# A change to a kernel

A Trainium2 kernel in Tile for eight cores. Each change is traced through the code before it is run; then its result is given, and at the end why.

## The inputs

From the reference program:

~~~python
D_MODEL = 1024
BATCH = 1
SEQ = 512
DEPTH = 1
ATTN_HEADS = 8
ATTN_HEAD_DIM = 64
ATTN_WIDTH = ATTN_HEADS * ATTN_HEAD_DIM
GMLP_GROUPS = 8
GMLP_GROUP_DIM = 64
GMLP_WIDTH = GMLP_GROUPS * GMLP_GROUP_DIM
MIX_WIDTH = ATTN_WIDTH + GMLP_WIDTH
IN_COLS = 3 * ATTN_WIDTH + 2 * GMLP_WIDTH
Q_BLOCK = 128
GMLP_CHUNK = 128
PEER_HEADS = 8
PEER_N_KEYS = 128
PEER_N_EXPERTS = PEER_N_KEYS * PEER_N_KEYS
PEER_QUERY_DIM = 256
PEER_HALF = PEER_QUERY_DIM // 2
PEER_TOPK = 16
PEER_TOKEN_BLOCK = 128
PLE_DIM = 256
LN_EPS = 1e-5
DEEPNORM_ALPHA = (2.0 * DEPTH) ** 0.25
DEEPNORM_BETA = (8.0 * DEPTH) ** -0.25
kernel_name = "hybrid_sb_attn_gmlp_peer_deepnorm"
_drawn_inputs = setup_float32
def setup_float32(seed: int = 0) -> dict:
    key = jax.random.key(0)
    ks = jax.random.split(key, 24)
    f32 = jnp.float32
    n = lambda k, shape, s: jax.random.normal(k, shape, f32) * s
    L = DEPTH
    return {
        "x": n(ks[0], (BATCH, SEQ, D_MODEL), 1.0),
        "p": n(ks[1], (DEPTH, BATCH, SEQ, PLE_DIM), 1.0),
        "w_in": n(ks[2], (L, D_MODEL, IN_COLS), D_MODEL ** -0.5),
        "attn_out_g": 1.0 + n(ks[3], (L, ATTN_WIDTH), 0.05),
        "gmlp_vn_g": 1.0 + n(ks[4], (L, GMLP_WIDTH), 0.05),
        "gmlp_vn_b": n(ks[5], (L, GMLP_WIDTH), 0.02),
        "gmlp_ws": n(ks[6], (L, GMLP_GROUPS, GMLP_CHUNK, GMLP_CHUNK), GMLP_CHUNK ** -0.5),
        "gmlp_bs": 1.0 + n(ks[7], (L, GMLP_GROUPS, GMLP_CHUNK), 0.1),
        "gmlp_out_g": 1.0 + n(ks[8], (L, GMLP_WIDTH), 0.05),
        "w_out": n(ks[9], (L, MIX_WIDTH, D_MODEL), MIX_WIDTH ** -0.5 * DEEPNORM_BETA),
        "ln1_g": 1.0 + n(ks[10], (L, D_MODEL), 0.05),
        "ln1_b": n(ks[11], (L, D_MODEL), 0.02),
        "peer_wq": n(ks[12], (L, D_MODEL, PEER_HEADS * PEER_QUERY_DIM), D_MODEL ** -0.5),
        "peer_subkeys": n(ks[13], (L, PEER_HEADS, 2, PEER_N_KEYS, PEER_HALF), PEER_HALF ** -0.5),
        "peer_u": n(ks[14], (L, PEER_N_EXPERTS, D_MODEL), D_MODEL ** -0.5),
        "peer_v": n(ks[15], (L, PEER_N_EXPERTS, D_MODEL), DEEPNORM_BETA),
        "ln2_g": 1.0 + n(ks[16], (L, D_MODEL), 0.05),
        "ln2_b": n(ks[17], (L, D_MODEL), 0.02),
        "ple_wproj": n(ks[18], (L, PLE_DIM, D_MODEL), PLE_DIM ** -0.5 * DEEPNORM_BETA),
        "ple_wgate": n(ks[19], (L, D_MODEL, D_MODEL), D_MODEL ** -0.5),
        "ple_bgate": n(ks[20], (L, D_MODEL), 0.02),
        "ln3_g": 1.0 + n(ks[21], (L, D_MODEL), 0.05),
        "ln3_b": n(ks[22], (L, D_MODEL), 0.02),
    }
def setup_float32(seed=0):
    import zlib
    import numpy as np
    out = dict(_drawn_inputs(seed))
    spreads = {}
    factors = {'gmlp_vn_b': 3.793, 'ln2_b': 2.969, 'ple_bgate': 29.207, 'ln3_b': 2.835}
    for name, (base, spread) in spreads.items():
        noise = np.random.default_rng([zlib.crc32(name.encode()), seed]).standard_normal(out[name].shape)
        drawn = base * np.exp(spread * noise) if base else spread * noise
        out[name] = __import__('jax').numpy.asarray(drawn.astype(out[name].dtype))
    for name, factor in factors.items():
        out[name] = (out[name] * factor).astype(out[name].dtype)
    return out
def setup_inputs():
    return {k: jnp.asarray(v).astype(jnp.bfloat16) for k, v in setup_float32(0).items()}
~~~

## The kernel

This version passes the check below. Lines that stand in the diff are not repeated here, as marked.

~~~python
from concourse import mybir
import concourse.bass as bass
BF = mybir.dt.bfloat16
F32 = mybir.dt.float32
F16 = mybir.dt.float16
I32 = mybir.dt.int32
ALU = mybir.AluOpType
ACT = mybir.ActivationFunctionType
RG = [list(range(8))]
CORES = ("core_a", "core_b", "hbm")
ALPHA = 2.0 ** 0.25
# ... lines 12 to 18 stand in the diff
        "gmlp_ws": (None, CORES, None, None),
        "gmlp_bs": (None, CORES, None),
        "peer_wq": (None, None, CORES),
        "peer_subkeys": (None, CORES, None, None, None),
        "peer_u": (None, CORES, None),
        "peer_v": (None, CORES, None),
    }
def kernel(tc, ins, outs):
    nc = tc.nc
# ... lines 28 to 34 stand in the diff
    def P(shape, dt, name, tag, bufs):
        return ps.tile(shape, dt, name=name, tag=tag, bufs=bufs)
    def Z(shape, name, dt=F32):
        return P(shape, dt, name, "z", 4)
    def M(shape, name, dt=F32):
        return P(shape, dt, name, "m", 2)
# ... lines 41 to 53 stand in the diff
    gb = T([40, 128], BF, "gb")
    for i, nm in enumerate(("ln1_g", "ln1_b", "ln2_g", "ln2_b")):
        dma(out=gb[i * 8:i * 8 + 8, :], in_=ins[nm][0].rearrange("(k p) -> k p", p=128))
    dma(out=gb[32:40, 0:64], in_=ins["attn_out_g"][0].rearrange("(k p) -> k p", p=64))
    dma(out=gb[32:40, 64:128], in_=ins["gmlp_out_g"][0].rearrange("(k p) -> k p", p=64))
    vng = T([128, 64], BF, "vng")
    vnb = T([128, 64], BF, "vnb")
    dma(out=vng[:], in_=ins["gmlp_vn_g"][0].partition_broadcast(128))
# ... lines 62 to 82 stand in the diff
            r = T([128, 512], BF, "r_" + nm, tag=tag)
# ... lines 84 to 101 stand in the diff
    ntri = T([128, 128], F16, "ntri")
    nc.gpsimd.memset(ntri[:], -1.0)
    nc.gpsimd.affine_select(out=ntri[:], in_=ntri[:], compare_op=ALU.is_ge, fill=0.0, base=0, pattern=[[-1, 128]], channel_multiplier=1)
    none_ = T([128, 128], F16, "none_")
    nc.gpsimd.memset(none_[:], -1.0)
# ... lines 107 to 121 stand in the diff
    nc.gpsimd.memset(epst[:], EPS)
    iotn = T([128, 128], I32, "iotn")
# ... lines 124 to 152 stand in the diff
        nc.vector.tensor_mul(wT[:], pws[:], wmask[:])
        pgb = TP([128, 40], "pgb")
# ... lines 155 to 205 stand in the diff
        nc.vector.tensor_scalar(out=gmv[:], in0=gtot[:], scalar1=1.0 / 512, scalar2=None, op0=ALU.mult)
        gvar = T([128, 4], F32, "gvar")
        nc.vector.tensor_mul(gvar[:], gmv[:, :, 0], gmv[:, :, 0])
        nc.vector.tensor_sub(gvar[:], gmv[:, :, 1], gvar[:])
# ... lines 210 to 308 stand in the diff
        skT = T([128, 2, 128], BF, "skT")
        nc.vector.tensor_copy(skT[:], psk[:])
        wqT = T([128, 2, 8, 128], BF, "wqT", tag="oa0")
        for pp in range(2):
            pq = TP([128, 8, 128], "pq")
# ... lines 314 to 319 stand in the diff
            for kk in range(2):
# ... lines 321 to 333 stand in the diff
        wg3 = ins["ple_wgate"][0].rearrange("(k p) c -> p k c", p=128)
# ... lines 335 to 357 stand in the diff
        nc.vector.tensor_scalar(out=ia[:], in0=ti[:, :, 0, :], scalar1=127, scalar2=7, op0=ALU.bitwise_and, op1=ALU.logical_shift_left)
        nc.vector.tensor_scalar(out=ib[:], in0=ti[:, :, 1, :], scalar1=127, scalar2=None, op0=ALU.bitwise_and)
        mx = T([128, 4], F32, "mx")
        nc.vector.tensor_add(mx[:], top[:, :, 0, 0], top[:, :, 1, 0])
        v1 = T([128, 4, 16], F32, "v1")
        nc.vector.tensor_sub(v1[:], top[:, :, 0, :], mx[:].unsqueeze(2).to_broadcast([128, 4, 16]))
        groups = ((0, 1, 16), (1, 1, 8), (2, 2, 5), (4, 4, 3), (8, 8, 1))
        NC_ = 54
        cand = T([128, 4, NC_], F32, "cand")
        code = T([128, 4, NC_], I32, "code")
        o = 0
        for i0, ni, nj in groups:
            for dst, s1, s2, op in ((cand, v1[:], top[:, :, 1, :], ALU.add), (code, ia[:], ib[:], ALU.bitwise_or)):
                nc.vector.tensor_tensor(
                    out=dst[:, :, o:o + ni * nj].rearrange("p h (i j) -> p h i j", i=ni),
                    in0=s1[:, :, i0:i0 + ni].unsqueeze(3).to_broadcast([128, 4, ni, nj]),
                    in1=s2[:, :, 0:nj].unsqueeze(2).to_broadcast([128, 4, ni, nj]), op=op)
# ... lines 375 to 386 stand in the diff
        key = msk
        nc.vector.scalar_tensor_tensor(
# ... lines 389 to 399 stand in the diff
        nc.vector.tensor_scalar(out=abi[:, :, 1, :], in0=ki, scalar1=127, scalar2=None, op0=ALU.bitwise_and)
        graw = T([128, 4, 16], F32, "graw")
        nc.vector.tensor_scalar(out=graw[:].bitcast(I32), in0=ki, scalar1=-16384, scalar2=None, op0=ALU.bitwise_and)
        gz = T([128, 4], F32, "gz")
        nc.vector.tensor_reduce(out=gz[:], in_=graw[:], axis=mybir.AxisListType.X, op=ALU.add)
        nc.vector.reciprocal(gz[:], gz[:])
        keys = T([64, 4, 2, 3, 16], F16, "keys")
        for u in range(2):
# ... lines 408 to 432 stand in the diff
            def bc(v):
                return kT3[:, v, tt * 16:tt * 16 + 16].unsqueeze(1).to_broadcast([128, 128, 16])
            nc.vector.tensor_tensor(out=oa[:], in0=iorep[:], in1=bc(0), op=ALU.is_equal)
            nc.vector.tensor_tensor(out=ob[:], in0=iorep[:], in1=bc(1), op=ALU.is_equal)
# ... lines 437 to 450 stand in the diff
                    nc.tensor.matmul(pf[dh][:], at[:, a].rearrange("p r t -> p (r t)"), vw[a // 8][:, a % 8, dh * 512:dh * 512 + 512], start=a == 0, stop=a == 15)
# ... lines 452 to 458 stand in the diff
        y2 = T([128, 512], F32, "y2", tag="yy")
# ... lines 460 to 468 stand in the diff
        nc.vector.tensor_add(x2n[:], x2n[:], rows["ln2_b"][:])
        pgt = Z([128, 512], "pgt")
        for dh in range(2):
# ... lines 472 to 480 stand in the diff
        nc.vector.scalar_tensor_tensor(out=y3[:], in0=x2n[:], scalar=ALPHA, in1=tg[:], op0=ALU.mult, op1=ALU.add, accum_out=st3[:, 0:1])
        mv3, rs3 = layer_norm_stats(y3, st3, "3")
# ... lines 483 to 493 stand in the diff
~~~

## The check

Each version is built for the chip and then run in the instruction-level simulator with its race detector on. The run must end, and the outputs must be finite and agree with the reference within bounds. A version can fail by a data race, a semaphore race, a deadlock, NaN or inf, wrong values, a read of memory that it has not written, or a refusal by the build. The simulator fills memory that was never written with NaN and refuses most reads of bytes that still belong to an earlier tile. Tile gives a tile its slot at its first write; tiles of one tag take their slots in the order in which the code first writes them, while other ready work may be reordered; a deadlock over slots is found when the kernel is built.

## Change 1, to the kernel above

~~~diff
--- before.py
+++ after.py
@@ -12,7 +12,6 @@
 EPS = 1e-5
 def input_shard_spec():
     return {
-        "x": (None, CORES, None),
         "p": (None, None, CORES, None),
         "gmlp_vn_g": (None, CORES),
         "gmlp_vn_b": (None, CORES),
@@ -28,7 +27,8 @@
     out = outs[0]
     pid = nc.sync.partition_id()
     with tc.tile_pool(name="sb", bufs=1) as sb, tc.psum_pool(name="ps", bufs=1) as ps:
-        _body(tc, nc, ins, out, pid, sb, ps)
+        with tc.manual_schedule():
+            _body(tc, nc, ins, out, pid, sb, ps)
 def _body(tc, nc, ins, out, pid, sb, ps):
     def T(shape, dt, name, **kw):
         return sb.tile(shape, dt, name=name, **kw)
@@ -41,13 +41,19 @@
     def TP(shape, name, dt=BF):
         return P(shape, dt, name, "tp", 2)
     dma = nc.sync.dma_start
-    x_nat = T([128, 512], BF, "x_nat")
+    from concourse.masks import make_identity
+    idb = T([128, 128], BF, "idb")
+    make_identity(nc, idb[:])
+    warm = T([128, 512], BF, "warm", tag="e1")
+    nc.vector.memset(warm[:], 0.0)
+    nc.scalar.preload_act_table(ACT.Gelu)
+    xf = T([128, 4, 1024], BF, "xf", tag="Fr")
     xs = ins["x"][0]
-    for dh in range(2):
-        dma(out=x_nat[dh * 64:dh * 64 + 64, :], in_=xs[:, dh * 512:dh * 512 + 512])
+    for tt in range(4):
+        dma(out=xf[:, tt, :], in_=xs[tt * 128:tt * 128 + 128, :])
     win = T([128, 8, 8, 64], BF, "win", tag="or")
     w3 = ins["w_in"][0].rearrange("(k p) c -> p k c", p=128)
-    for slot, seg in ((0, 0), (1, 3), (2, 1), (3, 2), (4, 4)):
+    for slot, seg in ((4, 4), (3, 2), (1, 3), (0, 0), (2, 1)):
         dma(out=win[:, :, slot, :], in_=w3[:, :, bass.ds(pid * 64 + seg * 512, 64)])
     wsn = T([128, 128], BF, "wsn")
     dma(out=wsn[:], in_=ins["gmlp_ws"][0, 0])
@@ -62,21 +68,26 @@
     dma(out=vnb[:], in_=ins["gmlp_vn_b"][0].partition_broadcast(128))
     bsr = T([1, 128], BF, "bsr")
     dma(out=bsr[:], in_=ins["gmlp_bs"][0])
-    wor = T([128, 8, 1024], BF, "wor", tag="wor")
-    wo2 = ins["w_out"][0].rearrange("(g s d) c -> g d s c", g=2, s=8)
-    for s in range(0, 8, 2):
-        for g in range(2):
-            dma(out=wor[g * 64:g * 64 + 64, s:s + 2, :], in_=wo2[g, :, s:s + 2, :])
+    x_nat = T([128, 512], BF, "x_nat")
+    for dh in range(2):
+        dma(out=x_nat[dh * 64:dh * 64 + 64, :], in_=xs[bass.ds(pid * 64, 64), dh * 512:dh * 512 + 512])
     skn = T([128, 2, 128], BF, "skn")
     dma(out=skn[:], in_=ins["peer_subkeys"][0, 0].rearrange("p n k -> n p k"))
     wqn = T([128, 8, 256], BF, "wqn", tag="oa1")
     wq3 = ins["peer_wq"][0].rearrange("(k p) c -> p k c", p=128)
-    for s in range(0, 8, 4):
-        dma(out=wqn[:, s:s + 4, :], in_=wq3[:, s:s + 4, :])
+    for k in range(0, 8, 4):
+        dma(out=wqn[:, k:k + 4, :], in_=wq3[:, k:k + 4, :])
+    wor = T([128, 8, 1024], BF, "wor", tag="wor")
+    wo2 = ins["w_out"][0].rearrange("(g s d) c -> g d s c", g=2, s=8)
+    for k in range(0, 8, 2):
+        for g in range(2):
+            dma(out=wor[g * 64:g * 64 + 64, k:k + 2, :], in_=wo2[g, :, k:k + 2, :])
     un = [T([128, 8, 1024], BF, f"un{i}") for i in range(2)]
+    vw = [T([128, 8, 1024], BF, f"vw{i}") for i in range(2)]
     u3 = ins["peer_u"][0].rearrange("(a b) d -> b a d", b=128)
-    for a in range(16):
-        dma(out=un[a // 8][:, a % 8, :], in_=u3[:, a, :])
+    v3 = ins["peer_v"][0].rearrange("(a b) d -> b a d", b=128)
+    for a in range(8):
+        dma(out=un[0][:, a, :], in_=u3[:, a, :])
     rows = {}
     def load_rows(names):
         for nm, tag in names:
@@ -84,18 +95,6 @@
             for dh in range(2):
                 dma(out=r[dh * 64:dh * 64 + 64, :], in_=ins[nm][0, dh * 512:dh * 512 + 512].partition_broadcast(64))
             rows[nm] = r
-    load_rows((("ln1_g", "rg"), ("ln1_b", "rb")))
-    bgr = T([1, 1024], BF, "bgr")
-    dma(out=bgr[:], in_=ins["ple_bgate"][:, :])
-    pn = T([64, 256], BF, "pn")
-    dma(out=pn[:], in_=ins["p"][0, 0])
-    wpj = T([128, 2, 1024], BF, "wpj", tag="ga", bufs=2)
-    dma(out=wpj[:], in_=ins["ple_wproj"][0].rearrange("(k p) c -> p k c", p=128))
-    from concourse.masks import make_identity
-    idb = T([128, 128], BF, "idb")
-    make_identity(nc, idb[:])
-    idh = T([128, 128], F16, "idh")
-    nc.vector.tensor_copy(idh[:], idb[:])
     zneg = T([128, 128], BF, "zneg")
     nc.gpsimd.memset(zneg[:], 0.0)
     nc.gpsimd.affine_select(out=zneg[:], in_=zneg[:], compare_op=ALU.is_gt, fill=-30000.0, base=0, pattern=[[1, 128]], channel_multiplier=-1)
@@ -107,15 +106,8 @@
     wmask = T([128, 128], BF, "wmask")
     nc.gpsimd.memset(wmask[:], 1.0)
     nc.gpsimd.affine_select(out=wmask[:], in_=wmask[:], compare_op=ALU.is_ge, fill=0.0, base=0, pattern=[[1, 128]], channel_multiplier=-1)
-    pairm = T([128, 128], F32, "pairm")
-    for h in range(2):
-        sl = slice(h * 64, h * 64 + 64)
-        for c in range(2):
-            nc.vector.tensor_scalar(out=pairm[sl, c * 64:c * 64 + 64], in0=idb[sl, sl], scalar1=1.0 / 1024, scalar2=None, op0=ALU.mult)
-    sel = T([128, 2], BF, "sel")
-    nc.gpsimd.memset(sel[:], 0.0)
-    nc.gpsimd.memset(sel[0:64, 0:1], 1.0 / 512)
-    nc.gpsimd.memset(sel[64:128, 1:2], 1.0 / 512)
+    onesel = T([128, 1], BF, "onesel")
+    nc.gpsimd.memset(onesel[:], 1.0 / 512)
     ones1 = T([1, 64], BF, "ones1")
     nc.gpsimd.memset(ones1[:], 1.0)
     epst = T([128, 1], F32, "epst")
@@ -124,29 +116,72 @@
     nc.gpsimd.iota(iotn[:], [[1, 128]], base=0, channel_multiplier=0)
     iorep = T([128, 128, 16], F16, "iorep")
     nc.gpsimd.iota(iorep[:], [[1, 128], [0, 16]], base=0, channel_multiplier=0, allow_small_or_imprecise_dtypes=True)
-    warm = T([128, 512], BF, "warm", tag="e1")
-    nc.vector.memset(warm[:], 0.0)
-    xT = [T([128, 8, 4, 64], BF, f"xT{i}", tag=f"gr{i}") for i in range(2)]
+    idh = T([128, 128], F16, "idh")
+    nc.vector.tensor_copy(idh[:], idb[:])
+    pairm = T([128, 128], F32, "pairm")
+    for h in range(2):
+        sl = slice(h * 64, h * 64 + 64)
+        for c in range(2):
+            nc.vector.tensor_scalar(out=pairm[sl, c * 64:c * 64 + 64], in0=idb[sl, sl], scalar1=1.0 / 1024, scalar2=None, op0=ALU.mult)
     stall = T([128, 8, 8], F32, "stall")
-    mixr = T([128, 8, 64], F16, "mixr")
+    mixg = T([128, 8, 64], F16, "mixg")
+    mixa = T([128, 8, 64], F16, "mixa")
     x1A = [T([128, 8, 4, 64], F16, f"x1A{i}") for i in range(2)]
     keyr = T([64, 8, 48], F16, "keyr")
-    with tc.collective(replica_groups=RG, shared_outs=[t[:] for t in xT + [stall, mixr] + x1A + [keyr]], sems=7) as cc:
+    with tc.collective(replica_groups=RG, shared_outs=[t[:] for t in [stall, mixg, mixa] + x1A + [keyr]], sems=6) as cc:
         sems = list(cc.sems)
         def send(dst, src, **kw):
             s = sems.pop(0)
             inc = cc.remote_dma_broadcast_einops(dst, src, remote_sem=s, **kw)
-            cc.wait_inc(s, inc, acquire=[dst])
-        pxt = TP([128, 4, 2, 64], "pxt")
-        for c in range(4):
-            nc.tensor.transpose(pxt[:, c], x_nat[:, c * 128:c * 128 + 128], idb[:])
-        xl = T([128, 2, 4, 64], BF, "xl", tag="xl")
-        for dh in range(2):
-            (nc.vector.tensor_copy if dh == 0 else nc.scalar.copy)(xl[:, dh], pxt[:, :, dh, :])
-            send(xT[dh][:], xl[:, dh], repeat="R p c t -> S p R c t")
+            return lambda: cc.wait_inc(s, inc, acquire=[dst])
         pw = M([128, 512], "pw")
-        for i in range(10):
+        for i in range(6):
             nc.tensor.matmul(pw[:], warm[:, 0:128], warm[:], start=True, stop=True)
+        xT = [T([128, 4, 512], BF, f"xT{i}", tag=f"gr{i}") for i in range(2)]
+        for tt in range(4):
+            px = Z([128, 8, 128], f"px{tt}", BF)
+            for k in range(8):
+                nc.tensor.transpose(px[:, k], xf[:, tt, k * 128:k * 128 + 128], idb[:])
+            for i in range(2):
+                eng = nc.vector.tensor_copy if (tt + i) % 2 == 0 else nc.scalar.copy
+                eng(xT[i][:, :, tt * 128:tt * 128 + 128], px[:, i * 4:i * 4 + 4])
+        psV = M([128, 4, 128], "psV")
+        for tt in range(4):
+            for k in range(8):
+                nc.tensor.matmul(psV[:, tt, :], xT[k // 4][:, k % 4, tt * 128:tt * 128 + 128], win[:, k, 3:5, :], start=k == 0, stop=k == 7)
+        psA = Z([128, 512], "psA")
+        psB = Z([64, 512], "psB")
+        for k in range(8):
+            nc.tensor.matmul(psA[:], win[:, k, 0:2, :], xT[k // 4][:, k % 4, :], start=k == 0, stop=k == 7)
+        for k in range(8):
+            nc.tensor.matmul(psB[:], win[:, k, 2, :], xT[k // 4][:, k % 4, :], start=k == 0, stop=k == 7)
+        gv = T([128, 4, 64], F16, "gv")
+        nc.scalar.activation(gv[:], psV[:, :, 64:128], ACT.Gelu)
+        vh = T([128, 4, 64], F16, "vh")
+        nc.vector.tensor_copy(vh[:], psV[:, :, 0:64])
+        gst = T([128, 4, 2], F32, "gst")
+        gsq = T([128, 4, 64], F32, "gsq", tag="e0")
+        nc.vector.tensor_mul(gsq[:], gv[:], gv[:])
+        nc.vector.tensor_reduce(out=gst[:, :, 0], in_=gv[:], axis=mybir.AxisListType.X, op=ALU.add)
+        nc.vector.tensor_reduce(out=gst[:, :, 1], in_=gsq[:], axis=mybir.AxisListType.X, op=ALU.add)
+        rstall = send(stall[:], gst[:].rearrange("p a b -> p (a b)"), repeat="R p f -> S p R f")
+        gu = T([128, 512], F16, "gu", tag="fs2")
+        nc.scalar.activation(gu[64:128, :], psA[64:128, :], ACT.Gelu)
+        qT = T([128, 512], F16, "qT", tag="fs0")
+        kT = T([128, 512], F16, "kT", tag="fs1")
+        nc.vector.tensor_scalar(out=qT[0:64], in0=psA[0:64, :], scalar1=0.125, scalar2=None, op0=ALU.mult)
+        nc.scalar.preload_act_table(ACT.Softplus)
+        nc.vector.tensor_copy(kT[0:64], psB[:])
+        zt = [None] * 4
+        sp = T([128, 4, 512], F16, "sp", tag="gr2")
+        for j in (3, 2, 1, 0):
+            w = 512 - 128 * j
+            z = Z([128, w], f"z{j}")
+            nc.tensor.matmul(z[:], kT[0:64, j * 128:j * 128 + 128], qT[0:64, j * 128:], start=True, stop=False, skip_group_check=True)
+            nc.tensor.matmul(z[:, 0:128], idb[:], zneg[:], start=False, stop=True, skip_group_check=True)
+            zt[j] = z
+            nc.scalar.activation(sp[:, j, 0:w], z[:], ACT.Softplus)
+        nc.scalar.preload_act_table_set("natural_log_exp_and_others")
         pws = TP([128, 128], "pws")
         nc.tensor.transpose(pws[:], wsn[:], idb[:])
         wT = T([128, 128], BF, "wT")
@@ -155,51 +190,9 @@
         nc.tensor.transpose(pgb[:], gb[:], idb[0:40, 0:40])
         gbT = T([128, 40], F32, "gbT")
         nc.vector.tensor_copy(gbT[:], pgb[:])
-        def xk(k):
-            return xT[k // 4][:, :, k % 4, :]
-        psA = Z([128, 512], "psA")
-        psB = Z([64, 512], "psB")
-        for k in range(8):
-            nc.tensor.matmul(psA[:], win[:, k, 0:2, :], xk(k), start=k == 0, stop=k == 7)
-            nc.tensor.matmul(psB[:], win[:, k, 2, :], xk(k), start=k == 0, stop=k == 7)
-        psV = M([128, 4, 128], "psV")
-        for tt in range(4):
-            for k in range(8):
-                for u in range(2):
-                    nc.tensor.matmul(psV[u * 64:u * 64 + 64, tt, :], xT[k // 4][:, 2 * tt + u, k % 4, :], win[:, k, 3:5, :], start=k == 0, stop=k == 7)
-        qT = T([128, 512], F16, "qT", tag="fs0")
-        kT = T([128, 512], F16, "kT", tag="fs1")
-        nc.vector.tensor_scalar(out=qT[0:64], in0=psA[0:64, :], scalar1=0.125, scalar2=None, op0=ALU.mult)
-        nc.scalar.copy(kT[0:64], psB[:])
-        vh = T([128, 4, 64], F16, "vh")
-        nc.vector.tensor_copy(vh[:], psV[:, :, 0:64])
-        gv = T([128, 4, 64], F16, "gv")
-        nc.scalar.activation(gv[:], psV[:, :, 64:128], ACT.Gelu)
-        gu = T([128, 512], F16, "gu", tag="fs2")
-        nc.scalar.activation(gu[64:128, :], psA[64:128, :], ACT.Gelu)
-        zt = []
-        for j in range(4):
-            w = 512 - 128 * j
-            z = Z([128, w], f"z{j}")
-            nc.tensor.matmul(z[:], kT[0:64, j * 128:j * 128 + 128], qT[0:64, j * 128:], start=True, stop=False, skip_group_check=True)
-            nc.tensor.matmul(z[:, 0:128], idb[:], zneg[:], start=False, stop=True, skip_group_check=True)
-            zt.append(z)
-        sp = T([128, 4, 512], F16, "sp", tag="gr2")
-        for j in (3, 2, 1, 0):
-            w = 512 - 128 * j
-            nc.scalar.activation(sp[:, j, 0:w], zt[j][:], ACT.Softplus)
-        gst = T([128, 4, 2], F32, "gst")
-        gsq = T([128, 4, 64], F32, "gsq", tag="e0")
-        nc.vector.tensor_mul(gsq[:], gv[:], gv[:])
-        nc.vector.tensor_reduce(out=gst[:, :, 0], in_=gv[:], axis=mybir.AxisListType.X, op=ALU.add)
-        nc.vector.tensor_reduce(out=gst[:, :, 1], in_=gsq[:], axis=mybir.AxisListType.X, op=ALU.add)
-        send(stall[:], gst[:].rearrange("p a b -> p (a b)"), repeat="R p f -> S p R f")
-        for i in (3, 2, 1, 0):
-            for j in range(3, i - 1, -1):
-                w = 512 - 128 * j
-                off = (j - i) * 128
-                nc.tensor.matmul(zt[i][:, off:off + w], (ntri if i == j else none_)[:], sp[:, j, 0:w], start=False, stop=j == i, skip_group_check=True)
-        nc.scalar.preload_act_table_set("natural_log_exp_and_others")
+        ax = T([128, 512], F32, "ax", tag="tg")
+        nc.vector.tensor_scalar(out=ax[:], in0=x_nat[:], scalar1=ALPHA, scalar2=None, op0=ALU.mult)
+        rstall()
         gtot = T([128, 4, 2], F32, "gtot")
         nc.vector.tensor_reduce(out=gtot[:].rearrange("p a b -> p (a b)"), in_=stall[:].rearrange("p r f -> p f r"), axis=mybir.AxisListType.X, op=ALU.add)
         gmv = T([128, 4, 2], F32, "gmv")
@@ -210,99 +203,37 @@
         grs = T([128, 4], F32, "grs")
         nc.scalar.activation(grs[:], gvar[:], ACT.Ln, bias=epst[:])
         nc.scalar.activation(grs[:], grs[:], ACT.Exp, scale=-0.5)
-        aT = T([128, 4, 512], F16, "aT", tag="gr3")
-        for i in (0, 1, 2, 3):
-            w = 512 - 128 * i
-            nc.scalar.activation(aT[:, i, 0:w], zt[i][:], ACT.Exp)
-        psO = M([64, 512], "psO")
-        for i in range(4):
-            w = 512 - 128 * i
-            nc.tensor.matmul(psO[:, i * 128:], vh[:, i, :], aT[:, i, 0:w], start=i == 0, stop=i == 3, skip_group_check=True)
         vln = T([128, 4, 64], F32, "vln", tag="e0")
         for c in range(4):
             nc.vector.tensor_scalar(out=vln[:, c, :], in0=gv[:, c, :], scalar1=gmv[:, c, 0:1], scalar2=grs[:, c:c + 1], op0=ALU.subtract, op1=ALU.mult)
         nc.vector.tensor_mul(vln[:], vln[:], vng[:].unsqueeze(1).to_broadcast([128, 4, 64]))
         vlh = T([128, 4, 64], F16, "vlh")
         nc.vector.tensor_add(vlh[:], vln[:], vnb[:].unsqueeze(1).to_broadcast([128, 4, 64]))
+        aT = T([128, 4, 512], F16, "aT", tag="gr3")
+        psO = M([64, 512], "psO")
+        for i in (3, 2, 1, 0):
+            w = 512 - 128 * i
+            for j in range(3, i - 1, -1):
+                wj = 512 - 128 * j
+                off = (j - i) * 128
+                nc.tensor.matmul(zt[i][:, off:off + wj], (ntri if i == j else none_)[:], sp[:, j, 0:wj], start=False, stop=j == i, skip_group_check=True)
+            nc.scalar.activation(aT[:, i, 0:w], zt[i][:], ACT.Exp)
         psG = M([128, 512], "psG")
         for c in range(4):
             nc.tensor.matmul(psG[64:128, c * 128:c * 128 + 128], vlh[:, c, :], wT[:], start=True, stop=False, skip_group_check=True)
             nc.tensor.matmul(psG[64:128, c * 128:c * 128 + 128], ones1[:], bsr[:], start=False, stop=True, skip_group_check=True)
         mixT = T([128, 512], F16, "mixT", tag="fs3")
         nc.vector.tensor_mul(mixT[64:128, :], gu[64:128, :], psG[64:128, :])
-        nc.scalar.copy(mixT[0:64, :], psO[:])
-        send(mixr[:], mixT[:], rearrange="R p (S t) -> S p R t")
-        wos = T([128, 8, 1024], F16, "wos", tag="gh")
-        for s in range(8):
-            nc.vector.tensor_scalar(out=wos[:, s, :], in0=wor[:, s, :], scalar1=gbT[:, 32 + s:33 + s], scalar2=None, op0=ALU.mult)
-        msq = T([128, 8, 64], BF, "msq", tag="e1")
-        nc.vector.tensor_mul(msq[:], mixr[:], mixr[:])
-        psS = M([128, 2], "psS")
-        for s in range(8):
-            for dh in range(2):
-                nc.tensor.matmul(psS[dh * 64:dh * 64 + 64, :], msq[:, s, :], sel[:], start=s == 0, stop=s == 7)
-        psPa = Z([128, 512], "psPa")
-        psPg = Z([128, 512], "psPg")
-        for s in range(8):
-            for dh in range(2):
-                for g, pp in ((0, psPa), (1, psPg)):
-                    nc.tensor.matmul(pp[dh * 64:dh * 64 + 64, :], mixr[g * 64:g * 64 + 64, s, :], wos[g * 64:g * 64 + 64, s, dh * 512:dh * 512 + 512], start=s == 0, stop=s == 7)
-        rms = T([128, 2], F32, "rms")
-        nc.scalar.activation(rms[:], psS[:], ACT.Ln, bias=epst[:])
-        nc.scalar.activation(rms[:], rms[:], ACT.Exp, scale=-0.5)
-        def layer_norm_stats(y, st, nm):
-            sq = T([128, 512], BF, "sq", bufs=1)
-            nc.scalar.activation(sq[:], y[:], ACT.Square, accum_out=st[:, 1:2])
-            pst = M([128, 2], "pst" + nm)
-            nc.tensor.matmul(pst[:], pairm[:], st[:], start=True, stop=True)
-            mv = T([128, 2], F32, "mv" + nm)
-            nc.vector.tensor_copy(mv[:], pst[:])
-            var = T([128, 1], F32, "var" + nm)
-            nc.vector.tensor_mul(var[:], mv[:, 0:1], mv[:, 0:1])
-            nc.vector.tensor_sub(var[:], mv[:, 1:2], var[:])
-            rs = T([128, 1], F32, "rs" + nm)
-            nc.scalar.activation(rs[:], var[:], ACT.Ln, bias=epst[:])
-            nc.scalar.activation(rs[:], rs[:], ACT.Exp, scale=-0.5)
-            return mv, rs
-        y1 = T([128, 512], F32, "y1", tag="yy")
-        st1 = T([128, 2], F32, "st1")
-        ax = T([128, 512], F32, "ax", tag="tg")
-        nc.vector.tensor_scalar(out=ax[:], in0=x_nat[:], scalar1=ALPHA, scalar2=None, op0=ALU.mult)
-        nc.vector.scalar_tensor_tensor(out=y1[:], in0=psPa[:], scalar=rms[:, 0:1], in1=ax[:], op0=ALU.mult, op1=ALU.add)
-        nc.vector.scalar_tensor_tensor(out=y1[:], in0=psPg[:], scalar=rms[:, 1:2], in1=y1[:], op0=ALU.mult, op1=ALU.add, accum_out=st1[:, 0:1])
-        mv1, rs1 = layer_norm_stats(y1, st1, "1")
-        z1 = T([128, 512], F16, "z1", tag="zz")
-        nc.vector.tensor_scalar(out=z1[:], in0=y1[:], scalar1=mv1[:, 0:1], scalar2=rs1[:], op0=ALU.subtract, op1=ALU.mult)
-        def transpose_affine(z, dst, goff, nm):
-            pt = TP([128, 4, 2, 64], "pt" + nm, F16)
-            for c in range(4):
-                nc.tensor.transpose(pt[:, c], z[:, c * 128:c * 128 + 128], idh[:])
-            for dh in range(2):
-                for c in range(4):
-                    k = dh * 4 + c
-                    g, b = gbT[:, goff + k:goff + k + 1], gbT[:, goff + 8 + k:goff + 9 + k]
-                    if dh == 0:
-                        nc.vector.tensor_scalar(out=dst[:, k, :], in0=pt[:, c, dh], scalar1=g, scalar2=b, op0=ALU.mult, op1=ALU.add)
-                    else:
-                        nc.scalar.activation(dst[:, k, :], pt[:, c, dh], ACT.Identity, bias=b, scale=g)
-        x1T = T([128, 8, 64], F16, "x1T", tag="xxT")
-        transpose_affine(z1, x1T, 0, "1")
-        for dh in range(2):
-            send(x1A[dh][:], x1T[:, dh * 4:dh * 4 + 4, :], repeat="R p c t -> S p R c t")
-        x1n = T([128, 512], F32, "x1n", tag="xn")
-        nc.gpsimd.tensor_tensor(out=x1n[:], in0=z1[:], in1=rows["ln1_g"][:], op=ALU.mult)
-        nc.gpsimd.tensor_tensor(out=x1n[:], in0=x1n[:], in1=rows["ln1_b"][:], op=ALU.add)
-        ppT = TP([128, 2, 64], "ppT")
-        for k in range(2):
-            nc.tensor.transpose(ppT[:, k, :], pn[:, k * 128:k * 128 + 128], idb[0:64, 0:64])
-        pT = T([128, 2, 64], BF, "pT")
-        nc.vector.tensor_copy(pT[:], ppT[:])
-        pps = M([128, 512], "pps")
-        for k in range(2):
-            for dh in range(2):
-                nc.tensor.matmul(pps[dh * 64:dh * 64 + 64, :], pT[:, k, :], wpj[:, k, dh * 512:dh * 512 + 512], start=k == 0, stop=k == 1)
-        pph = T([128, 512], F16, "pph")
-        nc.scalar.mul(pph[:], pps[:], 0.5)
+        rmg = send(mixg[64:128], mixT[64:128, :], rearrange="R p (S t) -> S p R t")
+        for i in (3, 2, 1, 0):
+            c0 = i * 128
+            nc.tensor.matmul(psO[:, c0:c0 + 128], vh[:, i, :], aT[:, i, 0:128], start=True, stop=i == 0, skip_group_check=True)
+            if i < 3:
+                nc.tensor.matmul(psO[:, c0 + 128:], vh[:, i, :], aT[:, i, 128:512 - c0], start=False, stop=i == 0, skip_group_check=True)
+        mixO = T([64, 512], F16, "mixO")
+        nc.vector.tensor_copy(mixO[:, 0:256], psO[:, 0:256])
+        nc.scalar.copy(mixO[:, 256:512], psO[:, 256:512])
+        rma = send(mixa[0:64], mixO[:], rearrange="R p (S t) -> S p R t")
         psk = TP([128, 2, 128], "psk")
         for pp in range(2):
             nc.tensor.transpose(psk[:, pp, :], skn[:, pp, :], idb[:])
@@ -314,6 +245,82 @@
             for k in range(8):
                 nc.tensor.transpose(pq[:, k, :], wqn[:, k, pp * 128:pp * 128 + 128], idb[:])
             (nc.vector.tensor_copy if pp == 0 else nc.scalar.copy)(wqT[:, pp], pq[:])
+        wos = T([128, 8, 1024], F16, "wos", tag="gh")
+        for s in range(8):
+            nc.vector.tensor_scalar(out=wos[:, s, :], in0=wor[:, s, :], scalar1=gbT[:, 32 + s:33 + s], scalar2=None, op0=ALU.mult)
+        rmg()
+        msq = T([128, 8, 64], BF, "msq", tag="e1")
+        nc.vector.tensor_mul(msq[64:128], mixg[64:128], mixg[64:128])
+        psP, psS = [None, None], [None, None]
+        rms = T([128, 2], F32, "rms")
+        def wout(g, mix):
+            sl = slice(g * 64, g * 64 + 64)
+            psS[g] = TP([128, 1], f"psS{g}", F32)
+            for s in range(8):
+                for dh in range(2):
+                    nc.tensor.matmul(psS[g][dh * 64:dh * 64 + 64, :], msq[sl, s, :], onesel[sl], start=s == 0, stop=s == 7)
+            psP[g] = M([128, 512], f"psP{g}")
+            for s in range(8):
+                for dh in range(2):
+                    nc.tensor.matmul(psP[g][dh * 64:dh * 64 + 64, :], mix[sl, s, :], wos[sl, s, dh * 512:dh * 512 + 512], start=s == 0, stop=s == 7)
+            nc.scalar.activation(rms[:, g:g + 1], psS[g][:], ACT.Ln, bias=epst[:])
+            nc.scalar.activation(rms[:, g:g + 1], rms[:, g:g + 1], ACT.Exp, scale=-0.5)
+        wout(1, mixg)
+        y1 = T([128, 512], F32, "y1", tag="yy")
+        st1 = T([128, 2], F32, "st1")
+        nc.vector.scalar_tensor_tensor(out=ax[:], in0=psP[1][:], scalar=rms[:, 1:2], in1=ax[:], op0=ALU.mult, op1=ALU.add)
+        rma()
+        nc.vector.tensor_mul(msq[0:64], mixa[0:64], mixa[0:64])
+        wout(0, mixa)
+        nc.vector.scalar_tensor_tensor(out=y1[:], in0=psP[0][:], scalar=rms[:, 0:1], in1=ax[:], op0=ALU.mult, op1=ALU.add, accum_out=st1[:, 0:1])
+        junk = T([1, 8], F16, "junk")
+        dma(out=junk[:], in_=mixa[0:1, 0, 0:8])
+        for a in range(8, 16):
+            dma(out=un[1][:, a - 8, :], in_=u3[:, a, :])
+        load_rows((("ln1_g", "rg"), ("ln1_b", "rb")))
+        def ft(a, eng):
+            pu = Z([128, 8, 128], f"pu{a}", BF)
+            for k in range(8):
+                nc.tensor.transpose(pu[:, k, :], un[a // 8][:, a % 8, k * 128:k * 128 + 128], idb[:])
+            (nc.vector.tensor_copy if eng == 0 else nc.scalar.copy)(un[a // 8][:, a % 8, :], pu[:].rearrange("p k b -> p (k b)"))
+        def layer_norm_stats(y, st, nm):
+            sq = T([128, 512], BF, "sq", bufs=1)
+            nc.scalar.activation(sq[:], y[:], ACT.Square, accum_out=st[:, 1:2])
+            pst = TP([128, 2], "pst" + nm, F32)
+            nc.tensor.matmul(pst[:], pairm[:], st[:], start=True, stop=True)
+            mv = T([128, 2], F32, "mv" + nm)
+            nc.vector.tensor_copy(mv[:], pst[:])
+            nvar = T([128, 1], F32, "nvar" + nm)
+            nc.vector.scalar_tensor_tensor(out=nvar[:], in0=mv[:, 0:1], scalar=mv[:, 0:1], in1=mv[:, 1:2], op0=ALU.mult, op1=ALU.subtract)
+            rs = T([128, 1], F32, "rs" + nm)
+            nc.scalar.activation(rs[:], nvar[:], ACT.Ln, bias=epst[:], scale=-1.0)
+            nc.scalar.activation(rs[:], rs[:], ACT.Exp, scale=-0.5)
+            return mv, rs
+        ft(0, 0)
+        ft(1, 0)
+        mv1, rs1 = layer_norm_stats(y1, st1, "1")
+        z1 = T([128, 512], F16, "z1", tag="zz")
+        nc.vector.tensor_scalar(out=z1[:], in0=y1[:], scalar1=mv1[:, 0:1], scalar2=rs1[:], op0=ALU.subtract, op1=ALU.mult)
+        ft(2, 0)
+        ft(3, 1)
+        def transpose_affine(z, dst, goff, nm):
+            pt = TP([128, 4, 2, 64], "pt" + nm, F16)
+            for c in range(4):
+                nc.tensor.transpose(pt[:, c], z[:, c * 128:c * 128 + 128], idh[:])
+            for dh in range(2):
+                for c in range(4):
+                    k = dh * 4 + c
+                    g, b = gbT[:, goff + k:goff + k + 1], gbT[:, goff + 8 + k:goff + 9 + k]
+                    if c < 2:
+                        nc.vector.tensor_scalar(out=dst[dh][:, c, :], in0=pt[:, c, dh], scalar1=g, scalar2=b, op0=ALU.mult, op1=ALU.add)
+                    else:
+                        nc.scalar.activation(dst[dh][:, c, :], pt[:, c, dh], ACT.Identity, bias=b, scale=g)
+        x1T = [T([128, 4, 64], F16, f"x1T{i}", tag=f"xxT{i}") for i in range(2)]
+        transpose_affine(z1, x1T, 0, "1")
+        rx = [send(x1A[dh][:], x1T[dh][:], repeat="R p c t -> S p R c t") for dh in range(2)]
+        x1n = T([128, 512], F32, "x1n", tag="xn")
+        nc.gpsimd.tensor_tensor(out=x1n[:], in0=z1[:], in1=rows["ln1_g"][:], op=ALU.mult)
+        nc.gpsimd.tensor_tensor(out=x1n[:], in0=x1n[:], in1=rows["ln1_b"][:], op=ALU.add)
         wp = T([128, 8, 256], F16, "wp", tag="ga", bufs=2)
         for k2 in range(4):
             pwp = M([128, 2, 256], "pwp")
@@ -321,13 +328,12 @@
                 for pp in range(2):
                     nc.tensor.matmul(pwp[:, kk, pp * 128:pp * 128 + 128], wqT[:, pp, k2 * 2 + kk, :], skT[:, pp, :], start=True, stop=True)
             (nc.vector.tensor_copy if k2 % 2 == 0 else nc.scalar.copy)(wp[:, k2 * 2:k2 * 2 + 2, :], pwp[:])
-        for a in range(16):
-            pu = TP([128, 8, 128], "pu")
-            for k in range(8):
-                nc.tensor.transpose(pu[:, k, :], un[a // 8][:, a % 8, k * 128:k * 128 + 128], idb[:])
-            (nc.vector.tensor_copy if a % 2 == 0 else nc.scalar.copy)(un[a // 8][:, a % 8, :], pu[:].rearrange("p k b -> p (k b)"))
-        vw = [T([128, 8, 1024], BF, f"vw{i}") for i in range(2)]
-        v3 = ins["peer_v"][0].rearrange("(a b) d -> b a d", b=128)
+        for a in range(4, 16):
+            ft(a, a % 2)
+        nc.scalar.preload_act_table(ACT.Gelu)
+        rx[0]()
+        rx[1]()
+        dma(out=junk[:], in_=x1A[1][0:1, 0, 0, 0:8])
         for a in range(16):
             dma(out=vw[a // 8][:, a % 8, :], in_=v3[:, a, :])
         wgt = T([128, 8, 1024], BF, "wgt", tag="wor")
@@ -335,23 +341,38 @@
         for k in range(8):
             dma(out=wgt[:, k, :], in_=wg3[:, k, :])
         load_rows((("ln2_g", "e0"), ("ln2_b", "e1"), ("ln3_g", "rg"), ("ln3_b", "rb")))
-        psc = [Z([128, 2, 256], f"psc{i}") for i in range(2)]
+        bgr = T([1, 1024], BF, "bgr")
+        dma(out=bgr[:], in_=ins["ple_bgate"][:, :])
+        pn = T([64, 256], BF, "pn")
+        dma(out=pn[:], in_=ins["p"][0, 0])
+        wpj = T([128, 2, 1024], BF, "wpj", tag="wpj")
+        dma(out=wpj[:], in_=ins["ple_wproj"][0].rearrange("(k p) c -> p k c", p=128))
+        gh = T([128, 16, 8, 64], F16, "gh", tag="gh")
+        def hstep(a):
+            ph = Z([128, 512], "ph")
+            for k in range(8):
+                nc.tensor.matmul(ph[:], un[a // 8][:, a % 8, k * 128:k * 128 + 128], x1A[k // 4][:, :, k % 4, :], start=k == 0, stop=k == 7)
+            nc.scalar.activation(gh[:, a].rearrange("p r t -> p (r t)"), ph[:], ACT.Gelu)
+        psc = [Z([128, 256], f"psc{i}") for i in range(4)]
         for tt in range(4):
             for k in range(8):
                 for u in range(2):
-                    nc.tensor.matmul(psc[tt // 2][u * 64:u * 64 + 64, tt % 2, :], x1A[k // 4][:, 2 * tt + u, k % 4, :], wp[:, k, :], start=k == 0, stop=k == 7)
+                    nc.tensor.matmul(psc[tt][u * 64:u * 64 + 64, :], x1A[k // 4][:, 2 * tt + u, k % 4, :], wp[:, k, :], start=k == 0, stop=k == 7)
         pk = T([128, 4, 2, 128], F32, "pk", tag="ob0")
-        for i in range(2):
-            nc.vector.scalar_tensor_tensor(
-                out=pk[:, 2 * i:2 * i + 2].rearrange("p a b c -> p (a b) c").bitcast(I32), in0=psc[i][:].rearrange("p a (b c) -> p (a b) c", b=2).bitcast(I32),
-                scalar=-128, in1=iotn[:].unsqueeze(1).to_broadcast([128, 4, 128]), op0=ALU.bitwise_and, op1=ALU.bitwise_or)
         top = T([128, 4, 2, 16], F32, "top")
         pk2a = T([128, 4, 2, 128], F32, "pk2a", tag="ob1")
         for tt in range(4):
+            nc.vector.scalar_tensor_tensor(
+                out=pk[:, tt].bitcast(I32), in0=psc[tt][:].rearrange("p (b c) -> p b c", b=2).bitcast(I32),
+                scalar=-128, in1=iotn[:].unsqueeze(1).to_broadcast([128, 2, 128]), op0=ALU.bitwise_and, op1=ALU.bitwise_or)
             for pp in range(2):
                 nc.vector.max(out=top[:, tt, pp, 0:8], in_=pk[:, tt, pp])
+            for pp in range(2):
                 nc.vector.match_replace(out=pk2a[:, tt, pp], in_to_replace=top[:, tt, pp, 0:8], in_values=pk[:, tt, pp], imm_value=-3.0e38)
+            for pp in range(2):
                 nc.vector.max(out=top[:, tt, pp, 8:16], in_=pk2a[:, tt, pp])
+        for a in range(0, 3):
+            hstep(a)
         ti = top[:].bitcast(I32)
         ia = T([128, 4, 16], I32, "ia")
         ib = T([128, 4, 16], I32, "ib")
@@ -375,12 +396,20 @@
             o += ni * nj
         gexp = T([128, 4, NC_], F32, "gexp")
         nc.scalar.activation(gexp[:], cand[:], ACT.Exp)
+        nc.scalar.preload_act_table(ACT.Gelu)
+        for a in range(3, 7):
+            hstep(a)
         th = T([128, 4, 16], F32, "th")
-        for tt in range(4):
-            c2 = T([128, NC_], F32, "c2", tag="c2", bufs=4)
-            nc.vector.max(out=th[:, tt, 0:8], in_=cand[:, tt])
-            nc.vector.match_replace(out=c2[:], in_to_replace=th[:, tt, 0:8], in_values=cand[:, tt], imm_value=-3.0e38)
-            nc.vector.max(out=th[:, tt, 8:16], in_=c2[:])
+        def top16(dst, src, imm):
+            tmp = T([128, 4, NC_], F32, "c2", tag="c2", bufs=1)
+            for p0 in (0, 2):
+                for tt in (p0, p0 + 1):
+                    nc.vector.max(out=dst[:, tt, 0:8], in_=src[:, tt])
+                for tt in (p0, p0 + 1):
+                    nc.vector.match_replace(out=tmp[:, tt], in_to_replace=dst[:, tt, 0:8], in_values=src[:, tt], imm_value=imm)
+                for tt in (p0, p0 + 1):
+                    nc.vector.max(out=dst[:, tt, 8:16], in_=tmp[:, tt])
+        top16(th, cand, -3.0e38)
         msk = T([128, 4, NC_], F32, "msk", tag="cm")
         nc.vector.tensor_tensor(out=msk[:], in0=cand[:], in1=th[:, :, 15:16].to_broadcast([128, 4, NC_]), op=ALU.is_ge)
         nc.vector.tensor_mul(msk[:], msk[:], gexp[:])
@@ -389,11 +418,7 @@
             out=key[:].rearrange("p a b -> p (a b)").bitcast(I32), in0=msk[:].rearrange("p a b -> p (a b)").bitcast(I32), scalar=-16384,
             in1=code[:].rearrange("p a b -> p (a b)"), op0=ALU.bitwise_and, op1=ALU.bitwise_or)
         k16 = T([128, 4, 16], F32, "k16")
-        for tt in range(4):
-            c3 = T([128, NC_], F32, "c3", tag="c2", bufs=4)
-            nc.vector.max(out=k16[:, tt, 0:8], in_=key[:, tt])
-            nc.vector.match_replace(out=c3[:], in_to_replace=k16[:, tt, 0:8], in_values=key[:, tt], imm_value=-1.0)
-            nc.vector.max(out=k16[:, tt, 8:16], in_=c3[:])
+        top16(k16, key, -1.0)
         ki = k16[:].bitcast(I32)
         abi = T([128, 4, 2, 16], I32, "abi")
         nc.vector.tensor_scalar(out=abi[:, :, 0, :], in0=ki, scalar1=16383, scalar2=7, op0=ALU.bitwise_and, op1=ALU.logical_shift_right)
@@ -408,25 +433,22 @@
             sl = slice(u * 64, u * 64 + 64)
             nc.vector.tensor_copy(keys[:, :, u, 0:2, :], abi[sl])
             nc.vector.tensor_mul(keys[:, :, u, 2, :], graw[sl], gz[sl].unsqueeze(2).to_broadcast([64, 4, 16]))
-        send(keyr[:], keys[:].rearrange("p u w v k -> p (u w) (v k)"), rearrange="R q S f -> S q R f")
+        rkey = send(keyr[:], keys[:].rearrange("p u w v k -> p (u w) (v k)"), rearrange="R q S f -> S q R f")
+        rkey()
     Gr = [T([128, 8, 16, 16], F16, f"Gr{i}", tag=f"gr{i}") for i in range(4)]
-    Fr = T([128, 8, 512], F16, "Fr")
+    Fr = T([128, 8, 512], F16, "Fr", tag="Fr")
     Or = T([128, 8, 512], BF, "Or", tag="or")
     with tc.collective(replica_groups=RG, shared_outs=[t[:] for t in Gr + [Fr, Or]], sems=13) as cc:
         sems = list(cc.sems)
-        gh = T([128, 16, 8, 64], F16, "gh", tag="gh")
-        for a in range(16):
-            ph = M([128, 512], "ph")
-            for k in range(8):
-                nc.tensor.matmul(ph[:], un[a // 8][:, a % 8, k * 128:k * 128 + 128], x1A[k // 4][:, :, k % 4, :], start=k == 0, stop=k == 7)
-            nc.scalar.activation(gh[:, a].rearrange("p r t -> p (r t)"), ph[:], ACT.Gelu)
-        pkt = TP([128, 3, 64], "pkt", F16)
         kv = T([64, 3, 8, 16], F16, "kv")
         nc.vector.tensor_copy(kv[:], keyr[:].rearrange("p r (v k) -> p v r k", v=3))
+        pkt = TP([128, 3, 64], "pkt", F16)
         for v in range(3):
             nc.tensor.transpose(pkt[:, v, :], kv[:, v].rearrange("p r k -> p (r k)"), idh[0:64, 0:64])
         kT3 = T([128, 3, 64], F16, "kT3")
         nc.vector.tensor_copy(kT3[:], pkt[:])
+        hstep(7)
+        rG = []
         for tt in range(4):
             oa = T([128, 128, 16], F16, "oa", tag=f"oa{tt % 2}")
             ob = T([128, 128, 16], F16, "ob", tag=f"ob{tt % 2}")
@@ -437,14 +459,21 @@
             nc.vector.tensor_tensor(out=oa[:], in0=oa[:], in1=bc(2), op=ALU.mult)
             gs = T([128, 8, 16, 16], F16, "gs", tag="ga", bufs=2)
             for q in range(4):
-                pg = TP([128, 4, 128], "pg", F32)
+                pg = (TP if q % 2 == 0 else M)([128, 4, 128], "pg", F32)
                 for t in range(4):
                     nc.tensor.matmul(pg[:, t, :], ob[:, :, q * 4 + t], oa[:, :, q * 4 + t], start=True, stop=True)
                 nc.scalar.copy(gs[:].rearrange("p s a t -> p (s a) t")[:, :, q * 4:q * 4 + 4], pg[:].rearrange("p t a -> p a t"))
-            send2(cc, sems, Gr[tt][:], gs[:], rearrange="R p S a t -> S p R a t")
+            rG.append(send2(cc, sems, Gr[tt][:], gs[:], rearrange="R p S a t -> S p R a t"))
+            for a in (8 + 2 * tt, 9 + 2 * tt):
+                hstep(a)
+        rF = []
         for tt in range(4):
+            rG[tt]()
             at = T([128, 16, 8, 16], F16, "at", tag="ga", bufs=2)
-            nc.vector.tensor_tensor(out=at[:], in0=gh[:, :, :, tt * 16:tt * 16 + 16], in1=Gr[tt][:].rearrange("p r a t -> p a r t"), op=ALU.mult)
+            grv = Gr[tt][:].rearrange("p r a t -> p a r t")
+            for hf in range(2):
+                sl = slice(hf * 8, hf * 8 + 8)
+                nc.vector.tensor_tensor(out=at[:, sl], in0=gh[:, sl, :, tt * 16:tt * 16 + 16], in1=grv[:, sl], op=ALU.mult)
             pf = [Z([128, 512], f"pf{dh}") for dh in range(2)]
             for a in range(16):
                 for dh in range(2):
@@ -452,7 +481,22 @@
             for dh in range(2):
                 fs = T([128, 512], F16, "fs", tag=f"fs{(tt * 2 + dh) % 4}")
                 (nc.vector.tensor_copy if dh == 0 else nc.scalar.copy)(fs[:], pf[dh][:])
-                send2(cc, sems, Fr[dh * 64 + tt * 16:dh * 64 + tt * 16 + 16], fs[:], rearrange="R (S q) f -> S q R f")
+                rF.append(send2(cc, sems, Fr[dh * 64 + tt * 16:dh * 64 + tt * 16 + 16], fs[:], rearrange="R (S q) f -> S q R f"))
+            if tt == 0:
+                ppT = TP([128, 2, 64], "ppT")
+                for k in range(2):
+                    nc.tensor.transpose(ppT[:, k, :], pn[:, k * 128:k * 128 + 128], idb[0:64, 0:64])
+                pT = T([128, 2, 64], BF, "pT")
+                nc.vector.tensor_copy(pT[:], ppT[:])
+                pps = M([128, 512], "pps")
+                for k in range(2):
+                    for dh in range(2):
+                        nc.tensor.matmul(pps[dh * 64:dh * 64 + 64, :], pT[:, k, :], wpj[:, k, dh * 512:dh * 512 + 512], start=k == 0, stop=k == 1)
+                pph = T([128, 512], F16, "pph")
+                nc.scalar.mul(pph[:], pps[:], 0.5)
+        nc.scalar.preload_act_table_set("natural_log_exp_and_others")
+        for r in rF:
+            r()
         pr = Z([128, 512], "pr")
         for r in range(8):
             nc.tensor.matmul(pr[:], idh[:], Fr[:, r, :], start=r == 0, stop=r == 7)
@@ -460,9 +504,10 @@
         st2 = T([128, 2], F32, "st2")
         nc.vector.scalar_tensor_tensor(out=y2[:], in0=x1n[:], scalar=ALPHA, in1=pr[:], op0=ALU.mult, op1=ALU.add, accum_out=st2[:, 0:1])
         mv2, rs2 = layer_norm_stats(y2, st2, "2")
+        nc.scalar.preload_act_table(ACT.Tanh)
         z2 = T([128, 512], F16, "z2", tag="zz")
         nc.vector.tensor_scalar(out=z2[:], in0=y2[:], scalar1=mv2[:, 0:1], scalar2=rs2[:], op0=ALU.subtract, op1=ALU.mult)
-        x2T = T([128, 8, 64], F16, "x2T", tag="xxT")
+        x2T = [T([128, 4, 64], F16, f"x2T{i}", tag=f"xxT{i}") for i in range(2)]
         transpose_affine(z2, x2T, 16, "2")
         x2n = T([128, 512], F32, "x2n", tag="xn")
         nc.vector.tensor_mul(x2n[:], z2[:], rows["ln2_g"][:])
@@ -472,9 +517,10 @@
             nc.tensor.matmul(pgt[dh * 64:dh * 64 + 64, :], ones1[:], bgr[:, dh * 512:dh * 512 + 512], start=True, stop=False)
         for k in range(8):
             for dh in range(2):
-                nc.tensor.matmul(pgt[dh * 64:dh * 64 + 64, :], x2T[:, k, :], wgt[:, k, dh * 512:dh * 512 + 512], start=False, stop=k == 7)
+                nc.tensor.matmul(pgt[dh * 64:dh * 64 + 64, :], x2T[k // 4][:, k % 4, :], wgt[:, k, dh * 512:dh * 512 + 512], start=False, stop=k == 7)
         tg = T([128, 512], F32, "tg", tag="tg")
         nc.scalar.activation(tg[:], pgt[:], ACT.Tanh, scale=0.5)
+        nc.scalar.preload_act_table_set("natural_log_exp_and_others")
         nc.vector.scalar_tensor_tensor(out=tg[:], in0=tg[:], scalar=1.0, in1=pph[:], op0=ALU.add, op1=ALU.mult)
         y3 = T([128, 512], F32, "y3", tag="yy")
         st3 = T([128, 2], F32, "st3")
@@ -483,11 +529,11 @@
         nc.vector.scalar_tensor_tensor(out=y3[:], in0=y3[:], scalar=mv3[:, 0:1], in1=rows["ln3_g"][:], op0=ALU.subtract, op1=ALU.mult)
         ob_ = T([128, 512], BF, "ob_", tag="xl")
         nc.vector.scalar_tensor_tensor(out=ob_[:], in0=y3[:], scalar=rs3[:], in1=rows["ln3_b"][:], op0=ALU.mult, op1=ALU.add)
-        send2(cc, sems, Or[:], ob_[:], repeat="R p f -> S p R f")
+        send2(cc, sems, Or[:], ob_[:], repeat="R p f -> S p R f")()
         ov = out[0].rearrange("(r t) (h f) -> h t r f", r=8, h=2)
         for dh in range(2):
             dma(out=ov[dh], in_=Or[dh * 64:dh * 64 + 64])
 def send2(cc, sems, dst, src, **kw):
     s = sems.pop(0)
     inc = cc.remote_dma_broadcast_einops(dst, src, remote_sem=s, **kw)
-    cc.wait_inc(s, inc, acquire=[dst])
+    return lambda: cc.wait_inc(s, inc, acquire=[dst])
~~~

### Trace

1. Inventory, in diff order.
- `x` leaves the shard spec; the body runs under `tc.manual_schedule()`.
- Loads: `xf` (tag `Fr`), `win` slot order, `x_nat` by `pid`, `wqn`, `wor`, `un`, `vw`.
- Constants: `sel` becomes `onesel`; `idh` and `pairm` move; `bgr`, `pn`, `wpj` move later, and `wpj` gets its own tag.
- First collective: `xT` becomes local; `mixr` splits into `mixg` and `mixa`; sems 7 to 6; `send` returns its wait.
- PSUM: `px`, `psV`, `psA`, `psB`, the `z` tiles, `psG`, `psO` split into two matmuls for each `i` below 3, `psS`/`psP` per `g`.
- Later: `ft`, `nvar`, split `x1T`, `psc` in four, `hstep` spread out, `top16`, deferred waits `rG` and `rF`, table preloads.

2. `x` now reaches each core whole: [512, 1024]. `xf[:, tt, :]` reads rows 0:128 up to 384:512. `x_nat` reads `xs[bass.ds(pid * 64, 64), ...]`; for pid 7 that is rows 448:512. In bounds.

3. Transposed x: `px{tt}` holds 8*128 bf16 = 2048 bytes, one bank. Half `i` copies `px[:, i * 4:i * 4 + 4]` to `xT[i][:, :, tt*128:...]`. Readers use `xT[k // 4][:, k % 4, ...]`: k=0 reads chunk 0, k=5 reads xT[1] chunk 1, k=7 chunk 3. The layouts agree.

4. Could the code order block on PSUM slots? Tag `z`, 4 slots: px0..px3, psA, psB, z3, z2, z1, z0. z1 takes psA's slot, whose readers `gu` and `qT` are earlier in the code; z0 takes psB's, read by `kT` earlier. All four z tiles are last read by the `Exp` loop, before `ft(0)`. The four `psc` tiles are read into `pk` before `hstep(0)`. Tag `m`, by first write: pw, psV, psG, psO, psP1, psP0. psG needs pw done; psO needs psV, read by `gv` and `vh`; psP1 follows `mixT`, psP0 follows `mixO`. Tag `tp`: each tile is read before the second one after it. No cycle here.

5. Semaphores: the first collective sends stall, mixg, mixa, two x1A, keyr: 6 against `sems=6`. The second sends 4 + 8 + 1 = 13 against `sems=13`. Each deferred lambda captures its own `s`, a local of that call. Every wait is called: `rstall()`, `rmg()`, `rma()`, `rx[0]()`, `rx[1]()`, `rkey()`, `rG[tt]()`, all of `rF`, and Or at once. Each precedes the first reader of its destination.

6. `mixg` is filled only at 64:128 and `mixa` at 0:64. Readers: `msq[64:128]` from `mixg[64:128]`, `msq[0:64]` from `mixa[0:64]`, and `wout(g, mix)` with `sl` of that half. `junk` reads `mixa[0:1, 0, 0:8]`, after `rma()`. No unwritten half is touched.

7. `psP{g}` and `psS{g}`: row tiles 64 (g=1) and 0 (g=0) write different banks. Within one bank, dh=0 and dh=1 cover partitions 0:64 and 64:128, distinct quadrants, so their interleaved starts do not clear each other.

8. `psO`: with several starts in one bank, does each partial sum survive? The old loop had `start=i == 0` over all 512 columns, then only accumulations. The new loop writes partitions 0:64 of one 512-fp32 bank. The Trainium skill's PSUM page says a first matmul clears the written-bits of the whole 2 KiB bank on the quadrants it writes, and a later matmul without that flag overwrites where the bit is clear.
- i=3, c0=384: `start=True` on 384:512. Bits cleared, then set on 384:512; data = K3.
- i=2, c0=256: `start=True` on 256:384 clears the bank's bits, those of 384:512 included. The second matmul, `psO[:, c0 + 128:]`, `start=False`, covers 384:512: bits clear, so it overwrites. K3 is lost.
- i=1, c0=128: the start clears again; the second matmul overwrites 256:512. K2 is lost in both blocks.
- i=0: the start on 0:128 clears; the second matmul overwrites 128:512 with K0 alone.
At the end query blocks 1, 2 and 3 hold only the contribution of key block 0. The diagonal and nearer blocks, where stick-breaking puts most weight, are gone.

9. Does anything restore those sums or stop the run? `skip_group_check=True` is on every one of these matmuls, so the group check is off. `mixO` copies psO directly, `rma` sends it, and `psS0` computes its mean square from it, so the RMS scaling magnifies what remains. Values stay finite. Of the other several-start banks, `psG` finishes each 128-column pair before the next start; `psV` finishes k=0..7 per tt; `pg` and `pwp` use one matmul per region. Overwritten bits do no harm there. The z tiles have one start each, so their later `start=False` updates accumulate.

10. `psO` is read out by VectorE (0:256) and ScalarE (256:512) from one bank. Tile's same-bank tracking orders two engines on one tensor, so no collision.

11. `nvar` = mean*mean - E[y²] = -var; `Ln` with `scale=-1.0` and bias eps gives ln(var+eps). Correct. The `x1T[dh][:, c, :]` halves match the send and `x2T[k // 4][:, k % 4, :]`.

12. `hstep` covers 0-2, 3-6, 7, then 8+2tt and 9+2tt up to 15: all 16 slices of `gh` before `at`. `gh` takes the 16 KiB slot of `wos`, last read in `wout(0, ...)`. `ft` covers 0-3 and 4-15. `un[1]` is loaded before `ft(8)`.

13. Reused slots: `Fr` after `xf` (8 KiB each), `Gr0`/`Gr1` after `xT` (4 KiB each), `wgt` after `wor`. Readers of each earlier tile come earlier. `wpj` adds 4 KiB, `mixO` and the mix split 1 KiB each; growth is small.

14. Weighing: the one fault found is certain on every schedule, since TensorE matmuls run in program order. Nothing found stops the run earlier. The residual doubt is whether the simulator's clear covers the whole bank as the chip's does. The forecast is finite but wrong attention sums, hence wrong output.

Verdict before the run: it gives wrong values (chance of passing: 32 in 100).

### Result

The version was refused by the build.

~~~text
ValueError: Not enough space for pool "sb" with 210.59375 kb per partition, max_allocated=0 in MemoryType.SB. There was 207.8740234375 kb per partition left
Pool allocated at kernel.py:34
~~~

## Trying a fix

Pool "sb" needs 210.59375 kb per partition; 207.8740234375 kb is left, so 2.72 kb is missing. The change gives wpj, [128, 2, 1024] bf16, its own tag "wpj": 4 KiB that "ga" carried before; mixO and the split mixr add 1 KiB each. Removing one 4 KiB tag suffices. "ga" is busy with wp, gs and at while wpj waits for pps. The 2 KiB tags "yy" and "tg" are idle then: y1 and ax are read out before the load, y2 and tg are written after pps. Each takes one k half of wpj. Step 8's PSUM fault is also mended: one zero matmul from warm opens all 512 columns of psO, and every key block then accumulates. This keeps the order 3, 2, 1, 0.

~~~diff
--- before.py
+++ after.py
@@ -226,9 +226,8 @@
         nc.vector.tensor_mul(mixT[64:128, :], gu[64:128, :], psG[64:128, :])
         rmg = send(mixg[64:128], mixT[64:128, :], rearrange="R p (S t) -> S p R t")
+        nc.tensor.matmul(psO[:], warm[:, 0:64], warm[:], start=True, stop=False, skip_group_check=True)
         for i in (3, 2, 1, 0):
             c0 = i * 128
-            nc.tensor.matmul(psO[:, c0:c0 + 128], vh[:, i, :], aT[:, i, 0:128], start=True, stop=i == 0, skip_group_check=True)
-            if i < 3:
-                nc.tensor.matmul(psO[:, c0 + 128:], vh[:, i, :], aT[:, i, 128:512 - c0], start=False, stop=i == 0, skip_group_check=True)
+            nc.tensor.matmul(psO[:, c0:], vh[:, i, :], aT[:, i, 0:512 - c0], start=False, stop=i == 0, skip_group_check=True)
         mixO = T([64, 512], F16, "mixO")
         nc.vector.tensor_copy(mixO[:, 0:256], psO[:, 0:256])
@@ -346,6 +345,7 @@
         pn = T([64, 256], BF, "pn")
         dma(out=pn[:], in_=ins["p"][0, 0])
-        wpj = T([128, 2, 1024], BF, "wpj", tag="wpj")
-        dma(out=wpj[:], in_=ins["ple_wproj"][0].rearrange("(k p) c -> p k c", p=128))
+        wpj = [T([128, 1024], BF, f"wpj{k}", tag=("yy", "tg")[k]) for k in range(2)]
+        for k in range(2):
+            dma(out=wpj[k][:], in_=ins["ple_wproj"][0, k * 128:k * 128 + 128, :])
         gh = T([128, 16, 8, 64], F16, "gh", tag="gh")
         def hstep(a):
@@ -492,5 +492,5 @@
                 for k in range(2):
                     for dh in range(2):
-                        nc.tensor.matmul(pps[dh * 64:dh * 64 + 64, :], pT[:, k, :], wpj[:, k, dh * 512:dh * 512 + 512], start=k == 0, stop=k == 1)
+                        nc.tensor.matmul(pps[dh * 64:dh * 64 + 64, :], pT[:, k, :], wpj[k][:, dh * 512:dh * 512 + 512], start=k == 0, stop=k == 1)
                 pph = T([128, 512], F16, "pph")
                 nc.scalar.mul(pph[:], pps[:], 0.5)
~~~

Dropping the 4 KiB tag leaves 206.59 kb against 207.87 kb. "yy" and "tg" keep their 2 KiB size, and their tiles follow one another in code order without a cycle. The warm tile is still whole when psO opens, because msq takes "e1" later. The remaining risk is a fault that the space refusal hid, such as a race or slot order under the manual schedule, which no run has yet tested. Chance of passing: 66 in 100.

The patched version passed the check.

The run confirms that the tiles now fit and that the patched version has no race, deadlock or wrong value that the check finds. It does not show that the refusal hid no fault in change 1, because the patch also rewrites the `psO` matmuls. The patched version was not run on a chip. The patch cures the fault and keeps the change's order of work. It gives up the separate slot of `wpj`: its loads must follow the readers of `y1` and `ax`, and `y2` and `tg` must follow its readers, as the code already places them. No run tested the `psO` hunk alone, so its need is not proven.

## Why change 1 failed

The deciding rule is a sum over tags, each its largest tile times `bufs`, padded to 32 bytes, against the space left. The limit comes from the message. By this count the version before the change needed 209,504 bytes per partition and had about 3,359 free. Sharing one slot between tiles of different times had kept it within the limit; the change adds 6,144 bytes.

On a chip. The build refuses this version, so no program exists and nothing reaches a chip.

The trace in hindsight. Step 13 went wrong. It closed with "growth is small" and never asked how much was free. The Trainium skill's SBUF page gives about 208 KiB usable per partition. The printed shapes of the version before add up to 204.6 KiB, within 5 KiB of that, so the total had to be summed in bytes. Step 14's "Nothing found stops the run earlier" rested on this, and so did its forecast and the verdict of wrong values: the version was refused before it could give any value.

Step 8's finding, the repeated `start=True` in `psO` that clears bits of columns still accumulating, agrees with the skill's PSUM page. The build stopped first, so its effect was not run. The patched version does not have it: one matmul of the zero tile `warm` with `start=True` opens all 512 columns, and every later matmul into `psO` uses `start=False`.

To carry over. When a change gives a tile its own tag, adds, enlarges or splits a tile, or raises `bufs` in a nearly full pool, add up the pool in bytes per partition, tags times `bufs`, before and after, and compare the growth with the space that was free.
